# A change to a kernel

A Trainium2 kernel in Tile. Each change is traced through the code before it is run; then its result is given, and at the end why.

## The inputs

From the reference program:

~~~python
D_MODEL = 1024
BATCH = 1
SEQ = 512
DEPTH = 2
ATTN_HEADS_PER_GROUP = 8
ATTN_HEAD_DIM = 128
ATTN_WINDOWS = (128, 512, 2048)
ATTN_DILATIONS = (1, 4, 16)
N_ATTN_GROUPS = 3
ATTN_BLOCK = 128
ROPE_THETA = 500000.0
ROPE_DIM = ATTN_HEAD_DIM // 4
ATTN_QKV_WIDTH = N_ATTN_GROUPS * 3 * ATTN_HEADS_PER_GROUP * ATTN_HEAD_DIM
ATTN_OUT_WIDTH = ATTN_HEADS_PER_GROUP * ATTN_HEAD_DIM
SSM_EXPAND = 2
SSM_D_INNER = SSM_EXPAND * D_MODEL
SSM_HEAD_DIM = 64
SSM_HEADS = SSM_D_INNER // SSM_HEAD_DIM
SSM_STATE = 128
SSM_GROUPS = 8
SSM_CONV = 4
SSM_CHUNK = 128
SSM_CONV_DIM = SSM_D_INNER + 2 * SSM_GROUPS * SSM_STATE
SSM_IN_WIDTH = SSM_D_INNER + SSM_CONV_DIM + SSM_HEADS
D_FF = 2816
FFN_CONV = 3
NORM_EPS = 1e-5
kernel_name = "hybrid_dilated_attn_mamba2_convffn"
_drawn_inputs = setup_inputs
def setup_inputs(seed: int = 0) -> dict:
    key = jax.random.key(seed)
    ks = jax.random.split(key, 20)
    n_attn = (DEPTH + 1) // 2
    n_ssm = DEPTH // 2
    f32 = jnp.float32
    def nrm(k, shape, scale):
        return jax.random.normal(k, shape, dtype=f32) * scale
    u = jax.random.uniform(ks[7], (n_ssm, SSM_HEADS), dtype=f32)
    dt0 = jnp.exp(u * (math.log(0.1) - math.log(0.001)) + math.log(0.001))
    dt0 = jnp.maximum(dt0, 1e-4)
    dt_bias = dt0 + jnp.log(-jnp.expm1(-dt0))
    a_log = jnp.log(jax.random.uniform(ks[8], (n_ssm, SSM_HEADS), dtype=f32, minval=1.0, maxval=16.0))
    return {
        "x": nrm(ks[0], (BATCH, SEQ, D_MODEL), 1.0),
        "mix_norm_w": 1.0 + nrm(ks[1], (DEPTH, D_MODEL), 0.02),
        "attn_w_qkv": nrm(ks[2], (n_attn, D_MODEL, ATTN_QKV_WIDTH), D_MODEL ** -0.5),
        "attn_w_o": nrm(ks[3], (n_attn, ATTN_OUT_WIDTH, D_MODEL), ATTN_OUT_WIDTH ** -0.5),
        "ssm_w_in": nrm(ks[4], (n_ssm, D_MODEL, SSM_IN_WIDTH), D_MODEL ** -0.5),
        "ssm_conv_w": nrm(ks[5], (n_ssm, SSM_CONV, SSM_CONV_DIM), SSM_CONV ** -0.5),
        "ssm_conv_b": nrm(ks[6], (n_ssm, SSM_CONV_DIM), 0.01),
        "ssm_dt_bias": dt_bias,
        "ssm_a_log": a_log,
        "ssm_d": 1.0 + nrm(ks[9], (n_ssm, SSM_HEADS), 0.1),
        "ssm_norm_w": 1.0 + nrm(ks[10], (n_ssm, SSM_D_INNER), 0.02),
        "ssm_w_out": nrm(ks[11], (n_ssm, SSM_D_INNER, D_MODEL), SSM_D_INNER ** -0.5),
        "ffn_norm_w": 1.0 + nrm(ks[12], (DEPTH, D_MODEL), 0.02),
        "ffn_w_up": nrm(ks[13], (DEPTH, D_MODEL, 2 * D_FF), D_MODEL ** -0.5),
        "ffn_conv_w": nrm(ks[14], (DEPTH, FFN_CONV, 2 * D_FF), FFN_CONV ** -0.5),
        "ffn_conv_b": nrm(ks[15], (DEPTH, 2 * D_FF), 0.01),
        "ffn_w_down": nrm(ks[16], (DEPTH, D_FF, D_MODEL), D_FF ** -0.5),
        "final_norm_w": 1.0 + nrm(ks[17], (D_MODEL,), 0.02),
    }
def setup_inputs(seed=0):
    import zlib
    import numpy as np
    out = dict(_drawn_inputs(seed))
    spreads = {}
    factors = {'ssm_conv_b': 5.482, 'ssm_norm_w': 4.131, 'ffn_conv_b': 5.106, 'final_norm_w': 2.876}
    for name, (base, spread) in spreads.items():
        noise = np.random.default_rng([zlib.crc32(name.encode()), seed]).standard_normal(out[name].shape)
        drawn = base * np.exp(spread * noise) if base else spread * noise
        out[name] = __import__('jax').numpy.asarray(drawn.astype(out[name].dtype))
    for name, factor in factors.items():
        out[name] = (out[name] * factor).astype(out[name].dtype)
    return out
~~~

## The kernel

This version passes the check below.

~~~python
import math
from contextlib import ExitStack
import numpy as np
import concourse.bass as bass
import concourse.tile as tile
from concourse import mybir
from concourse._compat import with_exitstack
F32 = mybir.dt.float32
F32R = mybir.dt.float32r
AF = mybir.ActivationFunctionType
ALU = mybir.AluOpType
P = 128
S = 512
D = 1024
KD = D // P
DFF = 2816
NFF = DFF // P
NH = 8
NG = 3
DIL = 4
HD = 128
ROPE = 32
THETA = 500000.0
NSH = 32
NSG = 8
NCH = S // P
EPS = 1e-5
NEG = -1e30
FF_PARTS = ((0, 8), (8, 8), (16, 6))
SSD_PARTS = ((0, 2), (2, 2), (4, 2), (6, 1), (7, 1))
WSO_AT = (0, 4, 8, 12, 14)
C_MIX = 0
C_FFN = C_MIX + 2 * KD
C_FIN = C_FFN + 2 * KD
C_GN = C_FIN + KD
C_SCW = C_GN + 16
C_SCB = C_SCW + 32 * 4
C_FCW = C_SCB + 32
C_FCB = C_FCW + 2 * 44 * 3
C_DSK = C_FCB + 2 * 44
C_DTB = C_DSK + 16
C_ALG = C_DTB + NSH
C_END = C_ALG + NSH
SWAP = [(i + 16) % 32 for i in range(32)]
@with_exitstack
def trunk(ctx: ExitStack, tc: tile.TileContext, A, out):
    nc = tc.nc
    V, SC, G, T = nc.vector, nc.scalar, nc.gpsimd, nc.tensor
    dma = nc.sync.dma_start
    cp = ctx.enter_context(tc.tile_pool(name="cp", bufs=1))
    wr = ctx.enter_context(tc.tile_pool(name="wr", bufs=4))
    wh = ctx.enter_context(tc.tile_pool(name="wh", bufs=4))
    k2 = ctx.enter_context(tc.tile_pool(name="k2", bufs=46))
    sm = ctx.enter_context(tc.tile_pool(name="sm", bufs=4))
    ps = ctx.enter_context(tc.tile_pool(name="ps", bufs=3, space=bass.MemoryType.PSUM))
    att = tc.tile_pool(name="att", bufs=2)
    s3 = att.__enter__()
    def mm_bank(name):
        return ps.tile([P, 512], F32, tag="mm", name=name, bufs=3)
    def aux_bank(name):
        return ps.tile([P, 512], F32, tag="aux", name=name, bufs=3)
    def two_banks(name):
        return ps.tile([P, 1024], F32, tag="S", name=name, bufs=1)
    def t2(name, dtype=F32):
        return k2.tile([P, 512], dtype, tag="t", name=name)
    par = cp.tile([P, C_END], F32, tag="par", name="par")
    ident = cp.tile([P, P], F32, tag="ident", name="ident")
    tri = cp.tile([P, P], F32, tag="tri", name="tri")
    sel_f = cp.tile([64, NSH], F32, tag="self", name="sel_f")
    sel = cp.tile([64, NSH], F32R, tag="sel", name="sel")
    ones = cp.tile([P, P], F32, tag="ones", name="ones")
    mhalf = cp.tile([P, 4], F32, tag="mhalf", name="mhalf")
    xh = [cp.tile([P, S], F32R, tag=f"xh{k}", name=f"xh{k}") for k in range(KD)]
    xl = [cp.tile([P, S], F32R, tag=f"xl{k}", name=f"xl{k}") for k in range(KD)]
    rbc = cp.tile([P, S], F32, tag="rbc", name="rbc")
    rcol = cp.tile([P, 4], F32, tag="rcol", name="rcol")
    dma(par, A["par"])
    V.memset(ones, 1.0)
    V.memset(mhalf, -0.5)
    def col(c):
        return par[:, c : c + 1]
    def load_unit(src, name, n=1024):
        raw = wr.tile([P, 1024], F32, tag="raw", name=f"raw_{name}")
        dma(raw[:, :n], src)
        hi = wh.tile([P, 1024], F32R, tag="hi", name=f"hi_{name}")
        lo = wh.tile([P, 1024], F32R, tag="lo", name=f"lo_{name}")
        SC.copy(hi[:, :n], raw[:, :n])
        V.tensor_tensor(lo[:, :n], raw[:, :n], hi.bitcast(F32)[:, :n], op=ALU.subtract)
        return hi, lo
    def mm3(dst, hi, lo, at, rh, rl, first, last):
        w_h = hi[:, at * P : (at + 1) * P]
        w_l = lo[:, at * P : (at + 1) * P]
        T.matmul(dst, w_h, rh, start=first, stop=False)
        T.matmul(dst, w_h, rl, start=False, stop=False)
        T.matmul(dst, w_l, rh, start=False, stop=last)
    def project(unit, name):
        hi, lo = unit
        t = mm_bank(name)
        for k in range(KD):
            mm3(t, hi, lo, k, xh[k], xl[k], k == 0, k == KD - 1)
        return t
    def prep(k, src, c_w, ssum):
        SC.activation(xh[k], src, AF.Copy, scale=col(c_w + k))
        V.scalar_tensor_tensor(
            xl[k], src, col(c_w + k), xh[k].bitcast(F32), op0=ALU.mult, op1=ALU.subtract
        )
        square(k, src, ssum)
    def square(k, src, ssum):
        if k == 0:
            SC.activation(ssum, src, AF.Square)
        else:
            sq = t2("sq")
            SC.activation(sq, src, AF.Square)
            G.tensor_tensor(ssum, ssum, sq, op=ALU.add)
    def inv_rms(ssum, n, r):
        p = aux_bank("ss")
        for j in range(4):
            T.matmul(p[:, j : j + 1], ssum[:, j * P : (j + 1) * P], ones[:, 0:1], start=True, stop=True)
        ms = sm.tile([P, 4], F32, tag="ms", name="ms")
        V.tensor_scalar(ms, p[:, 0:4], 1.0 / n, EPS, op0=ALU.mult, op1=ALU.add)
        G.tensor_tensor(r, ms, mhalf, op=ALU.pow)
    def along_free(r, name):
        p = aux_bank(name)
        for j in range(4):
            T.matmul(
                p[:, j * P : (j + 1) * P], r[:, j : j + 1].to_broadcast([P, P]), ident,
                start=True, stop=True,
            )
        return p
    def token_scale(ssum):
        inv_rms(ssum, D, rcol)
        p = along_free(rcol, "rb")
        SC.copy(rbc, p)
    ssum = t2("ssum")
    for k in range(KD):
        xp = t2(f"xp{k}")
        dma(xp, A["xp"][k])
        prep(k, xp, C_MIX, ssum)
    dma(ident, A["ident"])
    cr = t2("cr")
    sr = t2("sr")
    dma(cr, A["ropec"])
    dma(sr[0:ROPE, :], A["ropes"])
    masks = []
    for r in range(DIL):
        mk = s3.tile([P, 768], F32, tag="mask", name=f"mask{r}", bufs=4)
        dma(mk, A["mask"][r])
        masks.append(mk)
    token_scale(ssum)
    V.tensor_tensor(cr, cr, rbc, op=ALU.mult)
    V.tensor_tensor(sr[0:ROPE, :], sr[0:ROPE, :], rbc[0:ROPE, :], op=ALU.mult)
    dma(tri, A["tri"])
    dma(sel_f, A["sel"])
    V.tensor_copy(sel, sel_f)
    scale = HD ** -0.5
    oh, ol = [], []
    for h in range(NH):
        q, kk, vt = [], [], []
        for g in range(NG):
            for c, dst in ((0, q), (1, kk)):
                n = f"qk{h}{g}{c}"
                p = project(load_unit(A["wqkv"][(h * NG + g) * 3 + c], n), n)
                t = t2(n)
                V.tensor_tensor(t, p, cr, op=ALU.mult)
                rot = t2("rot" + n)
                V.stream_shuffle(rot[0:ROPE, :], p[0:ROPE, :], SWAP)
                G.tensor_tensor(rot[0:ROPE, :], rot[0:ROPE, :], sr[0:ROPE, :], op=ALU.mult)
                G.tensor_tensor(t[0:ROPE, :], t[0:ROPE, :], rot[0:ROPE, :], op=ALU.add)
                dst.append(t)
            n = f"v{h}{g}"
            p = project(load_unit(A["wqkv"][(h * NG + g) * 3 + 2], n), n)
            t = t2("vT" + n)
            V.tensor_tensor(t, p, rbc, op=ALU.mult)
            pv = aux_bank("pv")
            for j in range(4):
                T.transpose(pv[:, j * P : (j + 1) * P], t[:, j * P : (j + 1) * P], ident)
            vv = t2(n)
            SC.copy(vv, pv)
            vt.append(vv)
        po = aux_bank(f"po{h}")
        for r in range(DIL):
            rs = slice(r * P, (r + 1) * P)
            sc = two_banks("sc")
            T.matmul(sc[:, 0:512], q[0][:, rs], kk[0], start=True, stop=True)
            T.matmul(sc[:, 512:640], q[1][:, rs], kk[1][:, rs], start=True, stop=True)
            T.matmul(sc[:, 640:768], q[2][:, rs], kk[2][:, rs], start=True, stop=True)
            pr = s3.tile([P, 768], F32, tag="pr", name="pr", bufs=2)
            st = sm.tile([P, 4], F32, tag="st", name="st")
            V.tensor_tensor_reduce(
                out=pr, in0=sc[:, 0:768], in1=masks[r], scale=1.0, scalar=NEG * 2,
                op0=ALU.add, op1=ALU.max, accum_out=st[:, 0:1],
            )
            V.tensor_scalar(st[:, 1:2], st[:, 0:1], -scale, None, op0=ALU.mult)
            SC.activation(pr, pr, AF.Exp, bias=st[:, 1:2], scale=scale, accum_out=st[:, 2:3])
            V.reciprocal(st[:, 3:4], st[:, 2:3])
            V.tensor_scalar(pr, pr, st[:, 3:4], None, op0=ALU.mult)
            pt = s3.tile([P, 768], F32, tag="pt", name="pt", bufs=2)
            for a, n in ((0, 4), (4, 2)):
                pp = aux_bank("pp")
                for b in range(n):
                    T.transpose(pp[:, b * P : (b + 1) * P], pr[:, (a + b) * P : (a + b + 1) * P], ident)
                SC.copy(pt[:, a * P : (a + n) * P], pp[:, : n * P])
            for b in range(6):
                v = vt[0][:, b * P : (b + 1) * P] if b < 4 else vt[b - 3][:, rs]
                T.matmul(po[:, rs], v, pt[:, b * P : (b + 1) * P], start=b == 0, stop=b == 5)
        o_h, o_l = t2(f"oh{h}", F32R), t2(f"ol{h}", F32R)
        SC.copy(o_h, po)
        V.tensor_tensor(o_l, po, o_h.bitcast(F32), op=ALU.subtract)
        oh.append(o_h)
        ol.append(o_l)
    att.__exit__(None, None, None)
    lp = ctx.enter_context(tc.tile_pool(name="lp", bufs=1, reuse_waits="tile"))
    xr = [lp.tile([P, S], F32, tag=f"xr{k}", name=f"xr{k}") for k in range(KD)]
    for k in range(KD):
        dma(xr[k], A["xt"][k])
    def natural(ap):
        return ap.rearrange("p (l r) -> p r l", r=DIL)
    ssum = t2("ssum1")
    for m in range(KD):
        hi, lo = load_unit(A["wo"][m], f"wo{m}")
        p = mm_bank(f"wo{m}")
        for h in range(NH):
            mm3(p, hi, lo, h, oh[h], ol[h], h == 0, h == NH - 1)
        V.tensor_tensor(
            natural(xr[m]), natural(xr[m]), p.rearrange("p (r l) -> p r l", r=DIL), op=ALU.add
        )
        prep(m, xr[m], C_FFN, ssum)
    token_scale(ssum)
    def conv(dst, src, c_w, c_b, taps):
        SC.activation(dst, src, AF.Identity, bias=col(c_b), scale=col(c_w + taps - 1))
        for j in range(1, taps):
            V.scalar_tensor_tensor(
                dst[:, j:], src[:, : S - j], col(c_w + taps - 1 - j), dst[:, j:],
                op0=ALU.mult, op1=ALU.add,
            )
    def ffn(layer, done):
        for part, (c0, cn) in enumerate(FF_PARTS):
            gh, gl = [], []
            for c in range(c0, c0 + cn):
                ab = []
                for gu in range(2):
                    i = 2 * c + gu
                    n = f"u{layer}_{i}"
                    p = project(load_unit(A["wup"][layer * 44 + i], n), n)
                    us = t2("us" + n)
                    V.tensor_tensor(us, p, rbc, op=ALU.mult)
                    a = t2("a" + n)
                    conv(a, us, C_FCW + (layer * 44 + i) * 3, C_FCB + layer * 44 + i, 3)
                    ab.append(a)
                SC.activation(ab[0], ab[0], AF.Silu)
                G.tensor_tensor(ab[1], ab[0], ab[1], op=ALU.mult)
                g_h, g_l = t2(f"gh{c}", F32R), t2(f"gl{c}", F32R)
                SC.copy(g_h, ab[1])
                G.tensor_tensor(g_l, ab[1], g_h.bitcast(F32), op=ALU.subtract)
                gh.append(g_h)
                gl.append(g_l)
            for m in range(KD):
                n = cn * P
                i = (layer * len(FF_PARTS) + part) * KD + m
                hi, lo = load_unit(A["wdn"][i][:, :n], f"wd{i}", n)
                p = mm_bank(f"wd{i}")
                for c in range(cn):
                    mm3(p, hi, lo, c, gh[c], gl[c], c == 0, c == cn - 1)
                V.tensor_tensor(xr[m], xr[m], p, op=ALU.add)
                if part == len(FF_PARTS) - 1:
                    done(m)
    ssum_a = t2("ssum2")
    ffn(0, lambda m: prep(m, xr[m], C_MIX + KD, ssum_a))
    token_scale(ssum_a)
    def b3(ap, n):
        return ap.unsqueeze(3).to_broadcast([ap.shape[0], ap.shape[1], ap.shape[2], n])
    p = project(load_unit(A["wdt"], "wdt"), "wdt")
    draw = t2("draw")
    V.tensor_tensor(draw[0:NSH, :], p[0:NSH, :], rbc[0:NSH, :], op=ALU.mult)
    pd = aux_bank("pd")
    for j in range(NCH):
        T.transpose(pd[:, j * NSH : (j + 1) * NSH], draw[0:NSH, j * P : (j + 1) * P], ident[0:NSH, 0:NSH])
    c3 = lambda ap: ap.rearrange("p (c h) -> p c h", c=NCH)
    def cst(name):
        return lp.tile([P, P], F32, tag=name, name=name)
    z, e, s1, sq1, po1, dtt, adt = (cst(n) for n in ("z", "e", "s1", "sq1", "po1", "dtt", "adt"))
    acs, dec, cdec, alg = (cst(n) for n in ("acs", "dec", "cdec", "alg"))
    V.tensor_tensor(
        c3(z), c3(pd[:, 0:P]), par[:, C_DTB : C_DTB + NSH].unsqueeze(1).to_broadcast([P, NCH, NSH]),
        op=ALU.add,
    )
    V.scalar_tensor_tensor(e, z, -1.0, z, op0=ALU.mult, op1=ALU.max)
    SC.activation(e, e, AF.Exp, scale=-1.0)
    V.tensor_scalar(s1, e, 2.0, None, op0=ALU.add)
    V.reciprocal(s1, s1)
    V.tensor_tensor(s1, s1, e, op=ALU.mult)
    V.tensor_tensor(sq1, s1, s1, op=ALU.mult)
    V.tensor_scalar(po1, sq1, 1.0 / 17, None, op0=ALU.mult)
    for i in range(7, 0, -1):
        V.scalar_tensor_tensor(po1, po1, 1.0 / (2 * i + 1), sq1, op0=ALU.add, op1=ALU.mult)
    V.scalar_tensor_tensor(po1, po1, 1.0, s1, op0=ALU.add, op1=ALU.mult)
    V.tensor_scalar(z, z, 0.0, None, op0=ALU.max)
    V.scalar_tensor_tensor(dtt, po1, 2.0, z, op0=ALU.mult, op1=ALU.add)
    SC.activation(alg[:, 0:NSH], par[:, C_ALG : C_ALG + NSH], AF.Exp)
    V.scalar_tensor_tensor(
        c3(adt), c3(dtt), -1.0, alg[:, 0:NSH].unsqueeze(1).to_broadcast([P, NCH, NSH]),
        op0=ALU.mult, op1=ALU.mult,
    )
    pa = aux_bank("pa")
    T.matmul(pa[:, 0:P], tri, adt, start=True, stop=True)
    T.matmul(pa[:, P : 2 * P], ones, adt, start=True, stop=True)
    V.tensor_copy(acs, pa[:, 0:P])
    V.tensor_tensor(dec, pa[:, P : 2 * P], acs, op=ALU.subtract)
    SC.activation(dec, dec, AF.Exp)
    SC.activation(cdec, pa[:, P : 2 * P], AF.Exp)
    pr_ = aux_bank("prow")
    ad2 = lp.tile([P, NCH, 64], F32, tag="ad2", name="ad2")
    V.tensor_copy(ad2[:, :, 0:NSH], c3(adt))
    V.tensor_copy(ad2[:, :, NSH:64], c3(adt))
    for c in range(NCH):
        T.matmul(pr_[0:64, c * P : (c + 1) * P], ad2[:, c, :], tri, start=True, stop=True)
    ar = lp.tile([64, S], F32R, tag="ar", name="ar")
    arh = t2("arh", F32R)
    V.tensor_copy(arh[0:64, :], pr_[0:64, :])
    V.tensor_copy(ar[0:32, :], arh.bitcast(F32)[0:32, :])
    V.tensor_tensor(ar[32:64, :], pr_[32:64, :], arh.bitcast(F32)[32:64, :], op=ALU.subtract)
    dt3, dec3, cd3 = c3(dtt), c3(dec), c3(cdec)
    def ssm_tile(i, c_conv, name):
        p = project(load_unit(A["win"][i], name), name)
        us = t2("us" + name)
        V.tensor_tensor(us, p, rbc, op=ALU.mult)
        if c_conv is None:
            SC.activation(us, us, AF.Silu)
            return us
        a = t2("a" + name)
        conv(a, us, C_SCW + c_conv * 4, C_SCB + c_conv, 4)
        SC.activation(a, a, AF.Silu)
        return a
    def project_group(g, d):
        i = 6 * g
        return [
            lambda: d.update(x0=ssm_tile(i, 2 * g, f"xs{g}0")),
            lambda: d.update(b=ssm_tile(i + 2, 16 + g, f"b{g}")),
            lambda: d.update(c=ssm_tile(i + 3, 24 + g, f"c{g}")),
            lambda: d.update(x1=ssm_tile(i + 1, 2 * g + 1, f"xs{g}1")),
            lambda: d.update(z0=ssm_tile(i + 4, None, f"z{g}0")),
            lambda: d.update(z1=ssm_tile(i + 5, None, f"z{g}1")),
        ]
    two = lambda ap: ap.rearrange("p (h e) -> p h e", h=2)
    v4 = lambda ap, n=NCH: ap.rearrange("p (c h e) -> p c h e", c=n, h=2)
    def scan_group(g, d, ys):
        bt, ct, xs, zs = d["b"], d["c"], (d["x0"], d["x1"]), (d["z0"], d["z1"])
        heads = [slice(4 * g + 2 * x, 4 * g + 2 * x + 2) for x in range(2)]
        xdt, xdd, prev, ee, lm = [], [], [], [], []
        def by_token(x):
            px = aux_bank("px")
            for c in range(NCH):
                T.transpose(px[:, c * P : (c + 1) * P], xs[x][:, c * P : (c + 1) * P], ident)
            t, u = t2("xdt"), t2("xdd")
            V.tensor_tensor(v4(t), v4(px), b3(dt3[:, :, heads[x]], 64), op=ALU.mult)
            V.tensor_tensor(
                v4(u[:, 0:384], 3), v4(t[:, 0:384], 3), b3(dec3[:, 0:3, heads[x]], 64), op=ALU.mult
            )
            xdt.append(t)
            xdd.append(u)
        def states(x):
            pst = aux_bank("pst")
            for c in range(3):
                cs = slice(c * P, (c + 1) * P)
                T.matmul(pst[:, cs], btok[:, cs], xdd[x][:, cs], start=True, stop=True)
            t = t2("prev")
            SC.copy(t[:, 0:P], pst[:, 0:P])
            for c in range(1, 3):
                now, was = slice(c * P, (c + 1) * P), slice((c - 1) * P, c * P)
                V.tensor_tensor(
                    two(t[:, now]), two(t[:, was]),
                    cd3[:, c, heads[x]].unsqueeze(2).to_broadcast([P, 2, 64]), op=ALU.mult,
                )
                V.tensor_tensor(t[:, now], t[:, now], pst[:, now], op=ALU.add)
            prev.append(t)
        def decays(x):
            e_ = t2("ee")
            for hp in range(2):
                h = heads[x].start + hp
                pab = aux_bank("pab")
                T.matmul(pab, sel[:, h : h + 1].to_broadcast([64, P]), ar, start=True, stop=True)
                t = t2("lm")
                for c in range(NCH):
                    cs = slice(c * P, (c + 1) * P)
                    V.tensor_scalar(
                        t[:, cs], pab[:, cs], acs[:, c * NSH + h : c * NSH + h + 1], 0.0,
                        op0=ALU.subtract, op1=ALU.min,
                    )
                half = slice(hp * 64, (hp + 1) * 64)
                SC.activation(e_[half, P:512], pab[half, P:512], AF.Exp)
                SC.activation(t, t, AF.Exp)
                G.tensor_tensor(t, t, cb, op=ALU.mult)
                lm.append(t)
            ee.append(e_)
        def outputs(x):
            py = two_banks("py")
            for c in range(1, NCH):
                T.matmul(
                    py[:, 512 + c * P : 512 + (c + 1) * P], prev[x][:, (c - 1) * P : c * P],
                    ct[:, c * P : (c + 1) * P], start=True, stop=True,
                )
            for hp in range(2):
                for c in range(NCH):
                    cs = slice(c * P, (c + 1) * P)
                    T.matmul(
                        py[hp * 64 : (hp + 1) * 64, cs],
                        xdt[x][:, c * P + hp * 64 : c * P + (hp + 1) * 64], lm[2 * x + hp][:, cs],
                        start=True, stop=True,
                    )
            yt = t2("yt")
            V.tensor_tensor(ee[x][:, P:512], ee[x][:, P:512], py[:, 512 + P : 1024], op=ALU.mult)
            V.scalar_tensor_tensor(
                yt, xs[x], col(C_DSK + 2 * g + x), py[:, 0:512], op0=ALU.mult, op1=ALU.add
            )
            G.tensor_tensor(yt[:, P:512], yt[:, P:512], ee[x][:, P:512], op=ALU.add)
            G.tensor_tensor(yt, yt, zs[x], op=ALU.mult)
            sq = t2("gsq")
            SC.activation(sq, yt, AF.Square)
            return yt, sq
        by_token(0)
        pb = aux_bank("pb")
        for c in range(3):
            T.transpose(pb[:, c * P : (c + 1) * P], bt[:, c * P : (c + 1) * P], ident)
        btok = t2("btok")
        SC.copy(btok[:, 0:384], pb[:, 0:384])
        pc = aux_bank("pc")
        for c in range(NCH):
            cs = slice(c * P, (c + 1) * P)
            T.matmul(pc[:, cs], bt[:, cs], ct[:, cs], start=True, stop=True)
        cb = t2("cb")
        V.tensor_tensor(
            cb.rearrange("p (c i) -> p c i", c=NCH), pc.rearrange("p (c i) -> p c i", c=NCH),
            tri.unsqueeze(1).to_broadcast([P, NCH, P]), op=ALU.mult,
        )
        yield
        decays(0)
        states(0)
        by_token(1)
        yield
        y0, sq0 = outputs(0)
        decays(1)
        states(1)
        yield
        y1, sq1 = outputs(1)
        G.tensor_tensor(sq0, sq0, sq1, op=ALU.add)
        yield
        rg = sm.tile([P, 4], F32, tag="rg", name="rg")
        inv_rms(sq0, 2 * P, rg)
        yield
        prg = along_free(rg, "prg")
        for x, y in enumerate((y0, y1)):
            V.scalar_tensor_tensor(y, y, col(C_GN + 2 * g + x), prg, op0=ALU.mult, op1=ALU.mult)
            y_h, y_l = t2(f"yh{g}{x}", F32R), t2(f"yl{g}{x}", F32R)
            SC.copy(y_h, y)
            V.tensor_tensor(y_l, y, y_h.bitcast(F32), op=ALU.subtract)
            ys.append((y_h, y_l))
    ssum_b = t2("ssum3")
    def write_part(part, ys):
        g0, gn = SSD_PARTS[part]
        kn = 2 * gn
        mu = 8 // kn
        steps = []
        for i in range(KD // mu):
            unit = {}
            def load(unit=unit, i=i):
                n = f"wso{part}{i}"
                unit["w"] = load_unit(A["wso"][WSO_AT[part] + i], n)
            for m2 in range(mu):
                def step(unit=unit, i=i, m2=m2, load=load):
                    if m2 == 0:
                        load()
                    hi, lo = unit["w"]
                    m = mu * i + m2
                    p = mm_bank(f"wso{part}{m}")
                    for c in range(kn):
                        y_h, y_l = ys[2 * g0 + c]
                        mm3(p, hi, lo, m2 * kn + c, y_h, y_l, c == 0, c == kn - 1)
                    V.tensor_tensor(xr[m], xr[m], p, op=ALU.add)
                    if part == len(SSD_PARTS) - 1:
                        prep(m, xr[m], C_FFN + KD, ssum_b)
                steps.append(step)
        return steps
    ys = []
    tiles = [{} for _ in range(NSG)]
    for f in project_group(0, tiles[0]):
        f()
    waiting = []
    for g in range(NSG):
        ahead = project_group(g + 1, tiles[g + 1]) if g + 1 < NSG else []
        fill = []
        n = max(len(ahead), 1)
        share = -(-len(waiting) // n)
        for i in range(n):
            fill.append((ahead[i : i + 1], waiting[i * share : (i + 1) * share]))
        waiting = []
        core = scan_group(g, tiles[g], ys)
        live = True
        for a, w in fill:
            if live:
                live = next(core, StopIteration) is not StopIteration
            for f in a + w:
                f()
        for _ in core:
            pass
        for part, (g0, gn) in enumerate(SSD_PARTS):
            if g == g0 + gn - 1:
                waiting += write_part(part, ys)
    for f in waiting:
        f()
    token_scale(ssum_b)
    ssum_c = t2("ssum4")
    ffn(1, lambda m: square(m, xr[m], ssum_c))
    token_scale(ssum_c)
    for k in range(KD):
        ot = t2("ot")
        V.scalar_tensor_tensor(ot, xr[k], col(C_FIN + k), rbc, op0=ALU.mult, op1=ALU.mult)
        dma(out[k], ot)
def _constants():
    f = np.float32
    t = (np.arange(S).reshape(P, DIL).T).reshape(-1)
    half = ROPE // 2
    inv = (f(THETA) ** (-np.arange(0, ROPE, 2, dtype=f) / f(ROPE))).astype(f)
    ang = (t.astype(f)[:, None] * inv[None, :]).astype(f)
    c, s = np.cos(ang).T.astype(f), np.sin(ang).T.astype(f)
    ropec = np.ones((P, S), f)
    ropec[:half], ropec[half:ROPE] = c, c
    ropes = np.concatenate([-s, s], 0).astype(f)
    mask = np.full((DIL, P, 768), NEG, f)
    l = np.arange(P)
    for r in range(DIL):
        d = (l * DIL + r)[:, None] - t[None, :]
        mask[r, :, 0:512][(d >= 0) & (d <= 128)] = 0
    d = l[:, None] - l[None, :]
    mask[:, :, 512:640][:, (d >= 0)] = 0
    mask[:, :, 640:768][:, (d >= 0) & (d % 4 == 0)] = 0
    tri = (l[:, None] <= l[None, :]).astype(f)
    sel = np.tile(np.eye(NSH, dtype=f), (2, 1))
    return {
        "ropec": ropec, "ropes": ropes, "mask": mask, "ident": np.eye(P, dtype=f),
        "tri": tri, "sel": sel,
    }
def _cols(a):
    return np.asarray(a).reshape(-1, P).T
def _layout(i):
    a = {k: np.asarray(v) for k, v in i.items()}
    f = np.float32
    xt = a["x"].reshape(S, D).T
    xp = xt.reshape(D, P, DIL).transpose(0, 2, 1).reshape(KD, P, S)
    w = {"xt": xt.reshape(KD, P, S), "xp": xp}
    w["wqkv"] = (
        a["attn_w_qkv"][0].reshape(KD, P, NG, 3, NH, HD).transpose(4, 2, 3, 1, 0, 5).reshape(72, P, D)
    )
    w["wo"] = a["attn_w_o"][0].reshape(NH, P, KD, P).transpose(2, 1, 0, 3).reshape(KD, P, D)
    w["wup"] = (
        a["ffn_w_up"].reshape(2, KD, P, 2, NFF, P).transpose(0, 4, 3, 2, 1, 5).reshape(88, P, D)
    )
    dn = a["ffn_w_down"].reshape(2, NFF, P, KD, P)
    wdn = np.zeros((2, len(FF_PARTS), KD, P, 8, P), f)
    for part, (c0, cn) in enumerate(FF_PARTS):
        wdn[:, part, :, :, :cn] = dn[:, c0 : c0 + cn].transpose(0, 3, 2, 1, 4)
    w["wdn"] = wdn.reshape(-1, P, 1024)
    win = a["ssm_w_in"][0]
    tiles = win[:, : 48 * P].reshape(KD, P, 48, P).transpose(2, 1, 0, 3).reshape(48, P, D)
    order = []
    for g in range(NSG):
        order += [16 + 2 * g, 17 + 2 * g, 32 + g, 40 + g, 2 * g, 2 * g + 1]
    w["win"] = tiles[order]
    wdt = np.zeros((KD, P, P), f)
    wdt[:, :, :NSH] = win[:, 48 * P :].reshape(KD, P, NSH)
    w["wdt"] = wdt.transpose(1, 0, 2).reshape(P, D)
    wo = a["ssm_w_out"][0].reshape(NSG, 2, P, KD, P)
    units = []
    for g0, gn in SSD_PARTS:
        kn = 2 * gn
        t = wo[g0 : g0 + gn].reshape(kn, P, kn * KD // 8, 8 // kn, P)
        units.append(t.transpose(2, 1, 3, 0, 4).reshape(-1, P, D))
    w["wso"] = np.concatenate(units, 0)
    par = np.zeros((P, C_END), f)
    par[:, C_MIX:C_FFN] = _cols(a["mix_norm_w"])
    par[:, C_FFN:C_FIN] = _cols(a["ffn_norm_w"])
    par[:, C_FIN:C_GN] = _cols(a["final_norm_w"])
    par[:, C_GN:C_SCW] = _cols(a["ssm_norm_w"])
    par[:, C_SCW:C_SCB] = a["ssm_conv_w"][0].reshape(4, 32, P).transpose(2, 1, 0).reshape(P, -1)
    par[:, C_SCB:C_FCW] = _cols(a["ssm_conv_b"])
    fo = lambda t: t.reshape(t.shape[:-1] + (2, NFF, P))
    par[:, C_FCW:C_FCB] = fo(a["ffn_conv_w"]).transpose(4, 0, 3, 2, 1).reshape(P, -1)
    par[:, C_FCB:C_DSK] = fo(a["ffn_conv_b"]).transpose(3, 0, 2, 1).reshape(P, -1)
    par[:, C_DSK:C_DTB] = _cols(np.repeat(a["ssm_d"][0], 64))
    par[:, C_DTB:C_ALG] = a["ssm_dt_bias"]
    par[:, C_ALG:C_END] = a["ssm_a_log"]
    w["par"] = par
    return w
def kernel(**inputs):
    import concourse.bacc as bacc
    from concourse.bass_utils import run_bass_kernel_spmd
    arrays = {**_layout(inputs), **_constants()}
    nc = bacc.Bacc("TRN2", target_bir_lowering=False, num_devices=1)
    feed, aps = {}, {}
    for name, a in arrays.items():
        a = np.ascontiguousarray(a)
        feed[f"in_{name}"] = a
        aps[name] = nc.dram_tensor(f"in_{name}", a.shape, mybir.dt.from_np(a.dtype), kind="ExternalInput").ap()
    out = nc.dram_tensor("out", (KD, P, S), F32, kind="ExternalOutput").ap()
    with tile.TileContext(nc, schedule_with_timeline_sim=True) as tc:
        trunk(tc, aps, out)
    r = run_bass_kernel_spmd(nc, [feed], core_ids=[0])
    return np.ascontiguousarray(np.asarray(r.results[0]["out"]).reshape(D, S).T).reshape(1, S, D)
~~~

## The check

Each version is built for the chip and then run in the instruction-level simulator with its race detector on. The run must end, and the outputs must be finite and agree with the reference within bounds. A version can fail by a data race, a semaphore race, a deadlock, NaN or inf, wrong values, a read of memory that it has not written, or a refusal by the build. The simulator fills memory that was never written with NaN and refuses most reads of bytes that still belong to an earlier tile. Tile gives a tile its slot at its first write; tiles of one tag take their slots in the order in which the code first writes them, while other ready work may be reordered; a deadlock over slots is found when the kernel is built.

## Change 1, to the kernel above

~~~diff
--- before.py
+++ after.py
@@ -74,18 +74,20 @@
     xl = [cp.tile([P, S], F32R, tag=f"xl{k}", name=f"xl{k}") for k in range(KD)]
     rbc = cp.tile([P, S], F32, tag="rbc", name="rbc")
     rcol = cp.tile([P, 4], F32, tag="rcol", name="rcol")
-    dma(par, A["par"])
+    dma(par[:, :C_FFN], A["par"][:, :C_FFN])
     V.memset(ones, 1.0)
     V.memset(mhalf, -0.5)
     def col(c):
         return par[:, c : c + 1]
-    def load_unit(src, name, n=1024):
+    def load_unit(src, name, n=1024, pieces=1):
         raw = wr.tile([P, 1024], F32, tag="raw", name=f"raw_{name}")
-        dma(raw[:, :n], src)
         hi = wh.tile([P, 1024], F32R, tag="hi", name=f"hi_{name}")
         lo = wh.tile([P, 1024], F32R, tag="lo", name=f"lo_{name}")
-        SC.copy(hi[:, :n], raw[:, :n])
-        V.tensor_tensor(lo[:, :n], raw[:, :n], hi.bitcast(F32)[:, :n], op=ALU.subtract)
+        for i in range(pieces):
+            s = slice(i * n // pieces, (i + 1) * n // pieces)
+            dma(raw[:, s], src[:, s])
+            SC.copy(hi[:, s], raw[:, s])
+            V.tensor_tensor(lo[:, s], raw[:, s], hi.bitcast(F32)[:, s], op=ALU.subtract)
         return hi, lo
     def mm3(dst, hi, lo, at, rh, rl, first, last):
         w_h = hi[:, at * P : (at + 1) * P]
@@ -93,12 +95,32 @@
         T.matmul(dst, w_h, rh, start=first, stop=False)
         T.matmul(dst, w_h, rl, start=False, stop=False)
         T.matmul(dst, w_l, rh, start=False, stop=last)
-    def project(unit, name):
-        hi, lo = unit
+    early = {}
+    def project(src, name):
+        if name in early:
+            return early.pop(name)
+        hi, lo = load_unit(src, name)
         t = mm_bank(name)
         for k in range(KD):
             mm3(t, hi, lo, k, xh[k], xl[k], k == 0, k == KD - 1)
         return t
+    def norm_and_project(ssum, srcs):
+        units = [(load_unit(src, name), mm_bank(name), name) for src, name in srcs]
+        def part(i, ks):
+            (hi, lo), t, _ = units[i]
+            for k in ks:
+                mm3(t, hi, lo, k, xh[k], xl[k], k == 0, k == KD - 1)
+        part(0, range(KD - 1))
+        part(1, range(KD - 1))
+        part(0, [KD - 1])
+        part(1, [KD - 1])
+        inv_rms(ssum, D, rcol)
+        part(2, range(4))
+        p = along_free(rcol, "rb")
+        SC.copy(rbc, p)
+        part(2, range(4, KD))
+        for _, t, name in units:
+            early[name] = t
     def prep(k, src, c_w, ssum):
         SC.activation(xh[k], src, AF.Copy, scale=col(c_w + k))
         V.scalar_tensor_tensor(
@@ -112,10 +134,13 @@
             sq = t2("sq")
             SC.activation(sq, src, AF.Square)
             G.tensor_tensor(ssum, ssum, sq, op=ALU.add)
-    def inv_rms(ssum, n, r):
+    def inv_rms(ssum, n, r, more=None):
         p = aux_bank("ss")
         for j in range(4):
-            T.matmul(p[:, j : j + 1], ssum[:, j * P : (j + 1) * P], ones[:, 0:1], start=True, stop=True)
+            js = slice(j * P, (j + 1) * P)
+            T.matmul(p[:, j : j + 1], ssum[:, js], ones[:, 0:1], start=True, stop=more is None)
+            if more is not None:
+                T.matmul(p[:, j : j + 1], more[:, js], ones[:, 0:1], start=False, stop=True)
         ms = sm.tile([P, 4], F32, tag="ms", name="ms")
         V.tensor_scalar(ms, p[:, 0:4], 1.0 / n, EPS, op0=ALU.mult, op1=ALU.add)
         G.tensor_tensor(r, ms, mhalf, op=ALU.pow)
@@ -127,16 +152,63 @@
                 start=True, stop=True,
             )
         return p
-    def token_scale(ssum):
-        inv_rms(ssum, D, rcol)
-        p = along_free(rcol, "rb")
-        SC.copy(rbc, p)
+    def down(n, load, ms, operand, kn, done):
+        held = None
+        def finish():
+            m, p, hi, lo, at = held
+            mm3(p, hi, lo, at + kn - 1, *operand(kn - 1), kn == 1, True)
+            done(m, p)
+        for m in ms:
+            hi, lo, at = load(m)
+            p = mm_bank(f"{n}{m}")
+            for c in range(kn - 1):
+                mm3(p, hi, lo, at + c, *operand(c), c == 0, False)
+            if held:
+                finish()
+            held = (m, p, hi, lo, at)
+        finish()
+    vt = {}
+    def v_steps(g, half, pieces=1):
+        state = {}
+        def step(u):
+            n = f"v{g}{half}"
+            if u == 0:
+                state["p"] = [mm_bank(f"{n}{j}") for j in range(3)] + [aux_bank(f"{n}3")]
+            hi, lo = load_unit(A["wv"][(g * 2 + half) * 4 + u], f"{n}{u}", pieces=pieces if u == 0 else 1)
+            for j in range(4):
+                js = slice(j * P, (j + 1) * P)
+                for b in range(2):
+                    k = 2 * u + b
+                    bs = slice(b * 512, (b + 1) * 512)
+                    p = state["p"][j]
+                    T.matmul(p, xh[k][:, js], hi[:, bs], start=k == 0, stop=False)
+                    T.matmul(p, xl[k][:, js], hi[:, bs], start=False, stop=False)
+                    T.matmul(p, xh[k][:, js], lo[:, bs], start=False, stop=k == KD - 1)
+            if u == 3:
+                tiles = []
+                for j in range(4):
+                    v = t2(f"{n}_{j}")
+                    SC.activation(v, state["p"][j], AF.Copy, scale=rcol[:, j : j + 1])
+                    tiles.append(v)
+                vt[g, half] = tiles
+        return [lambda u=u: step(u) for u in range(4)]
     ssum = t2("ssum")
-    for k in range(KD):
-        xp = t2(f"xp{k}")
-        dma(xp, A["xp"][k])
-        prep(k, xp, C_MIX, ssum)
-    dma(ident, A["ident"])
+    first = v_steps(0, 0, 2)
+    with tc.manual_schedule(engines={mybir.EngineType.SP}):
+        for k in range(KD):
+            xp = t2(f"xp{k}")
+            dma(xp, A["xp"][k])
+            prep(k, xp, C_MIX, ssum)
+            if k % 2 == 0 and k < 6:
+                first[k // 2]()
+        dma(ident, A["ident"])
+        dma(par[:, C_FFN:], A["par"][:, C_FFN:])
+    inv_rms(ssum, D, rcol)
+    first[3]()
+    for f in v_steps(1, 0):
+        f()
+    rb = along_free(rcol, "rb")
+    SC.copy(rbc, rb)
     cr = t2("cr")
     sr = t2("sr")
     dma(cr, A["ropec"])
@@ -146,39 +218,35 @@
         mk = s3.tile([P, 768], F32, tag="mask", name=f"mask{r}", bufs=4)
         dma(mk, A["mask"][r])
         masks.append(mk)
-    token_scale(ssum)
     V.tensor_tensor(cr, cr, rbc, op=ALU.mult)
     V.tensor_tensor(sr[0:ROPE, :], sr[0:ROPE, :], rbc[0:ROPE, :], op=ALU.mult)
     dma(tri, A["tri"])
     dma(sel_f, A["sel"])
     V.tensor_copy(sel, sel_f)
+    for f in v_steps(2, 0):
+        f()
+    qk = {}
+    def qk_step(h, g, c):
+        n = f"qk{h}{g}{c}"
+        p = project(A["wqk"][(h * NG + g) * 2 + c], n)
+        t = t2(n)
+        V.tensor_tensor(t, p, cr, op=ALU.mult)
+        rot = t2("rot" + n)
+        V.stream_shuffle(rot[0:ROPE, :], p[0:ROPE, :], SWAP)
+        G.tensor_tensor(rot[0:ROPE, :], rot[0:ROPE, :], sr[0:ROPE, :], op=ALU.mult)
+        G.tensor_tensor(t[0:ROPE, :], t[0:ROPE, :], rot[0:ROPE, :], op=ALU.add)
+        qk[h, g, c] = t
+    def qk_steps(h):
+        return [lambda g=g, c=c: qk_step(h, g, c) for g in range(NG) for c in range(2)]
     scale = HD ** -0.5
     oh, ol = [], []
-    for h in range(NH):
-        q, kk, vt = [], [], []
-        for g in range(NG):
-            for c, dst in ((0, q), (1, kk)):
-                n = f"qk{h}{g}{c}"
-                p = project(load_unit(A["wqkv"][(h * NG + g) * 3 + c], n), n)
-                t = t2(n)
-                V.tensor_tensor(t, p, cr, op=ALU.mult)
-                rot = t2("rot" + n)
-                V.stream_shuffle(rot[0:ROPE, :], p[0:ROPE, :], SWAP)
-                G.tensor_tensor(rot[0:ROPE, :], rot[0:ROPE, :], sr[0:ROPE, :], op=ALU.mult)
-                G.tensor_tensor(t[0:ROPE, :], t[0:ROPE, :], rot[0:ROPE, :], op=ALU.add)
-                dst.append(t)
-            n = f"v{h}{g}"
-            p = project(load_unit(A["wqkv"][(h * NG + g) * 3 + 2], n), n)
-            t = t2("vT" + n)
-            V.tensor_tensor(t, p, rbc, op=ALU.mult)
-            pv = aux_bank("pv")
-            for j in range(4):
-                T.transpose(pv[:, j * P : (j + 1) * P], t[:, j * P : (j + 1) * P], ident)
-            vv = t2(n)
-            SC.copy(vv, pv)
-            vt.append(vv)
+    def attend(h):
+        q, kk = ([qk[h, g, c] for g in range(NG)] for c in range(2))
+        half = h // 4
+        es = slice(h % 4 * P, (h % 4 + 1) * P)
+        prs, pts = {}, {}
         po = aux_bank(f"po{h}")
-        for r in range(DIL):
+        def scores(r):
             rs = slice(r * P, (r + 1) * P)
             sc = two_banks("sc")
             T.matmul(sc[:, 0:512], q[0][:, rs], kk[0], start=True, stop=True)
@@ -194,20 +262,59 @@
             SC.activation(pr, pr, AF.Exp, bias=st[:, 1:2], scale=scale, accum_out=st[:, 2:3])
             V.reciprocal(st[:, 3:4], st[:, 2:3])
             V.tensor_scalar(pr, pr, st[:, 3:4], None, op0=ALU.mult)
+            prs[r] = pr
+        def by_key(r):
             pt = s3.tile([P, 768], F32, tag="pt", name="pt", bufs=2)
             for a, n in ((0, 4), (4, 2)):
                 pp = aux_bank("pp")
                 for b in range(n):
-                    T.transpose(pp[:, b * P : (b + 1) * P], pr[:, (a + b) * P : (a + b + 1) * P], ident)
+                    T.transpose(pp[:, b * P : (b + 1) * P], prs[r][:, (a + b) * P : (a + b + 1) * P], ident)
                 SC.copy(pt[:, a * P : (a + n) * P], pp[:, : n * P])
+            pts[r] = pt
+        def values(r):
+            rs = slice(r * P, (r + 1) * P)
             for b in range(6):
-                v = vt[0][:, b * P : (b + 1) * P] if b < 4 else vt[b - 3][:, rs]
-                T.matmul(po[:, rs], v, pt[:, b * P : (b + 1) * P], start=b == 0, stop=b == 5)
+                v = vt[0, half][b] if b < 4 else vt[b - 3, half][r]
+                T.matmul(po[:, rs], v[:, es], pts[r][:, b * P : (b + 1) * P], start=b == 0, stop=b == 5)
+        for r in range(DIL + 2):
+            if r >= 2:
+                values(r - 2)
+            if 1 <= r <= DIL:
+                by_key(r - 1)
+            if r < DIL:
+                scores(r)
+            if r < DIL + 1:
+                yield
         o_h, o_l = t2(f"oh{h}", F32R), t2(f"ol{h}", F32R)
         SC.copy(o_h, po)
         V.tensor_tensor(o_l, po, o_h.bitcast(F32), op=ALU.subtract)
         oh.append(o_h)
         ol.append(o_l)
+    def weave(core, stages, fill):
+        done = 0
+        for i in range(stages):
+            next(core, None)
+            until = -(-len(fill) * (i + 1) // stages)
+            for f in fill[done:until]:
+                f()
+            done = until
+    wo_held = {}
+    def wo_first(m):
+        hi, lo = load_unit(A["wo"][m], f"wo{m}")
+        p = mm_bank(f"wo{m}")
+        for h in range(NH - 1):
+            mm3(p, hi, lo, h, oh[h], ol[h], h == 0, False)
+        wo_held[m] = (hi, lo, p)
+    for f in qk_steps(0):
+        f()
+    for h in range(NH):
+        if h < NH - 1:
+            fill = qk_steps(h + 1)
+            if 1 <= h <= 3:
+                fill += v_steps(h - 1, 1)
+        else:
+            fill = [lambda m=m: wo_first(m) for m in range(3)]
+        weave(attend(h), DIL + 2, fill)
     att.__exit__(None, None, None)
     lp = ctx.enter_context(tc.tile_pool(name="lp", bufs=1, reuse_waits="tile"))
     xr = [lp.tile([P, S], F32, tag=f"xr{k}", name=f"xr{k}") for k in range(KD)]
@@ -217,15 +324,14 @@
         return ap.rearrange("p (l r) -> p r l", r=DIL)
     ssum = t2("ssum1")
     for m in range(KD):
-        hi, lo = load_unit(A["wo"][m], f"wo{m}")
-        p = mm_bank(f"wo{m}")
-        for h in range(NH):
-            mm3(p, hi, lo, h, oh[h], ol[h], h == 0, h == NH - 1)
+        if m not in wo_held:
+            wo_first(m)
+        hi, lo, p = wo_held[m]
+        mm3(p, hi, lo, NH - 1, oh[-1], ol[-1], False, True)
         V.tensor_tensor(
             natural(xr[m]), natural(xr[m]), p.rearrange("p (r l) -> p r l", r=DIL), op=ALU.add
         )
         prep(m, xr[m], C_FFN, ssum)
-    token_scale(ssum)
     def conv(dst, src, c_w, c_b, taps):
         SC.activation(dst, src, AF.Identity, bias=col(c_b), scale=col(c_w + taps - 1))
         for j in range(1, taps):
@@ -241,7 +347,7 @@
                 for gu in range(2):
                     i = 2 * c + gu
                     n = f"u{layer}_{i}"
-                    p = project(load_unit(A["wup"][layer * 44 + i], n), n)
+                    p = project(A["wup"][layer * 44 + i], n)
                     us = t2("us" + n)
                     V.tensor_tensor(us, p, rbc, op=ALU.mult)
                     a = t2("a" + n)
@@ -254,22 +360,24 @@
                 G.tensor_tensor(g_l, ab[1], g_h.bitcast(F32), op=ALU.subtract)
                 gh.append(g_h)
                 gl.append(g_l)
-            for m in range(KD):
-                n = cn * P
+            n = cn * P
+            def load(m):
                 i = (layer * len(FF_PARTS) + part) * KD + m
-                hi, lo = load_unit(A["wdn"][i][:, :n], f"wd{i}", n)
-                p = mm_bank(f"wd{i}")
-                for c in range(cn):
-                    mm3(p, hi, lo, c, gh[c], gl[c], c == 0, c == cn - 1)
+                return (*load_unit(A["wdn"][i][:, :n], f"wd{i}", n), 0)
+            def add(m, p):
                 V.tensor_tensor(xr[m], xr[m], p, op=ALU.add)
                 if part == len(FF_PARTS) - 1:
                     done(m)
+            down(f"wd{layer}{part}", load, range(KD), lambda c: (gh[c], gl[c]), cn, add)
+    def up_first(layer):
+        return [(A["wup"][layer * 44 + i], f"u{layer}_{i}") for i in range(3)]
+    norm_and_project(ssum, up_first(0))
     ssum_a = t2("ssum2")
     ffn(0, lambda m: prep(m, xr[m], C_MIX + KD, ssum_a))
-    token_scale(ssum_a)
+    norm_and_project(ssum_a, [(A["wdt"], "wdt"), (A["win"][0], "xs00"), (A["win"][2], "b0")])
     def b3(ap, n):
         return ap.unsqueeze(3).to_broadcast([ap.shape[0], ap.shape[1], ap.shape[2], n])
-    p = project(load_unit(A["wdt"], "wdt"), "wdt")
+    p = project(A["wdt"], "wdt")
     draw = t2("draw")
     V.tensor_tensor(draw[0:NSH, :], p[0:NSH, :], rbc[0:NSH, :], op=ALU.mult)
     pd = aux_bank("pd")
@@ -321,7 +429,7 @@
     V.tensor_tensor(ar[32:64, :], pr_[32:64, :], arh.bitcast(F32)[32:64, :], op=ALU.subtract)
     dt3, dec3, cd3 = c3(dtt), c3(dec), c3(cdec)
     def ssm_tile(i, c_conv, name):
-        p = project(load_unit(A["win"][i], name), name)
+        p = project(A["win"][i], name)
         us = t2("us" + name)
         V.tensor_tensor(us, p, rbc, op=ALU.mult)
         if c_conv is None:
@@ -344,7 +452,7 @@
     two = lambda ap: ap.rearrange("p (h e) -> p h e", h=2)
     v4 = lambda ap, n=NCH: ap.rearrange("p (c h e) -> p c h e", c=n, h=2)
     def scan_group(g, d, ys):
-        bt, ct, xs, zs = d["b"], d["c"], (d["x0"], d["x1"]), (d["z0"], d["z1"])
+        bt, ct, xs = d["b"], d["c"], (d["x0"], d["x1"])
         heads = [slice(4 * g + 2 * x, 4 * g + 2 * x + 2) for x in range(2)]
         xdt, xdd, prev, ee, lm = [], [], [], [], []
         def by_token(x):
@@ -413,7 +521,7 @@
                 yt, xs[x], col(C_DSK + 2 * g + x), py[:, 0:512], op0=ALU.mult, op1=ALU.add
             )
             G.tensor_tensor(yt[:, P:512], yt[:, P:512], ee[x][:, P:512], op=ALU.add)
-            G.tensor_tensor(yt, yt, zs[x], op=ALU.mult)
+            V.tensor_tensor(yt, yt, d[f"z{x}"], op=ALU.mult)
             sq = t2("gsq")
             SC.activation(sq, yt, AF.Square)
             return yt, sq
@@ -442,7 +550,7 @@
         states(1)
         yield
         y1, sq1 = outputs(1)
-        G.tensor_tensor(sq0, sq0, sq1, op=ALU.add)
+        V.tensor_tensor(sq0, sq0, sq1, op=ALU.add)
         yield
         rg = sm.tile([P, 4], F32, tag="rg", name="rg")
         inv_rms(sq0, 2 * P, rg)
@@ -459,61 +567,58 @@
         g0, gn = SSD_PARTS[part]
         kn = 2 * gn
         mu = 8 // kn
-        steps = []
-        for i in range(KD // mu):
-            unit = {}
-            def load(unit=unit, i=i):
-                n = f"wso{part}{i}"
-                unit["w"] = load_unit(A["wso"][WSO_AT[part] + i], n)
-            for m2 in range(mu):
-                def step(unit=unit, i=i, m2=m2, load=load):
-                    if m2 == 0:
-                        load()
-                    hi, lo = unit["w"]
-                    m = mu * i + m2
-                    p = mm_bank(f"wso{part}{m}")
-                    for c in range(kn):
-                        y_h, y_l = ys[2 * g0 + c]
-                        mm3(p, hi, lo, m2 * kn + c, y_h, y_l, c == 0, c == kn - 1)
-                    V.tensor_tensor(xr[m], xr[m], p, op=ALU.add)
-                    if part == len(SSD_PARTS) - 1:
-                        prep(m, xr[m], C_FFN + KD, ssum_b)
-                steps.append(step)
-        return steps
+        units = {}
+        def step(m):
+            i, at = divmod(m, mu)
+            if i not in units:
+                units[i] = load_unit(A["wso"][WSO_AT[part] + i], f"wso{part}{i}")
+            hi, lo = units[i]
+            p = mm_bank(f"wso{part}{m}")
+            for c in range(kn):
+                mm3(p, hi, lo, at * kn + c, *ys[2 * g0 + c], c == 0, c == kn - 1)
+            V.tensor_tensor(xr[m], xr[m], p, op=ALU.add)
+            if part == len(SSD_PARTS) - 1:
+                prep(m, xr[m], C_FFN + KD, ssum_b)
+        return [lambda m=m: step(m) for m in range(KD)]
     ys = []
     tiles = [{} for _ in range(NSG)]
-    for f in project_group(0, tiles[0]):
+    groups = [project_group(g, tiles[g]) for g in range(NSG)]
+    for f in groups[0]:
         f()
-    waiting = []
+    write = [write_part(i, ys) for i in range(len(SSD_PARTS))]
     for g in range(NSG):
-        ahead = project_group(g + 1, tiles[g + 1]) if g + 1 < NSG else []
-        fill = []
-        n = max(len(ahead), 1)
-        share = -(-len(waiting) // n)
-        for i in range(n):
-            fill.append((ahead[i : i + 1], waiting[i * share : (i + 1) * share]))
-        waiting = []
-        core = scan_group(g, tiles[g], ys)
-        live = True
-        for a, w in fill:
-            if live:
-                live = next(core, StopIteration) is not StopIteration
-            for f in a + w:
-                f()
-        for _ in core:
-            pass
-        for part, (g0, gn) in enumerate(SSD_PARTS):
-            if g == g0 + gn - 1:
-                waiting += write_part(part, ys)
-    for f in waiting:
+        fill = list(groups[g + 1]) if g < NSG - 1 else []
+        if g in (2, 4):
+            fill += write[g // 2 - 1]
+        if g == NSG - 2:
+            fill = fill[:4]
+        if g == NSG - 1:
+            fill = groups[g][4:] + write[2] + write[3]
+        weave(scan_group(g, tiles[g], ys), 6, fill)
+    for f in write[4]:
         f()
-    token_scale(ssum_b)
+    norm_and_project(ssum_b, up_first(1))
     ssum_c = t2("ssum4")
-    ffn(1, lambda m: square(m, xr[m], ssum_c))
-    token_scale(ssum_c)
+    last = {}
+    def finish(m):
+        if m < KD - 1:
+            square(m, xr[m], ssum_c)
+        else:
+            last["sq"] = t2("sq")
+            SC.activation(last["sq"], xr[m], AF.Square)
+        w = t2(f"xw{m}")
+        SC.activation(w, xr[m], AF.Copy, scale=col(C_FIN + m))
+        last[m] = w
+    ffn(1, finish)
+    inv_rms(ssum_c, D, rcol, last["sq"])
+    p = along_free(rcol, "rb")
+    SC.copy(rbc, p)
     for k in range(KD):
         ot = t2("ot")
-        V.scalar_tensor_tensor(ot, xr[k], col(C_FIN + k), rbc, op0=ALU.mult, op1=ALU.mult)
+        if k % 3 == 1:
+            G.tensor_tensor(ot, last[k], rbc, op=ALU.mult)
+        else:
+            V.tensor_tensor(ot, last[k], p, op=ALU.mult)
         dma(out[k], ot)
 def _constants():
     f = np.float32
@@ -547,8 +652,10 @@
     xt = a["x"].reshape(S, D).T
     xp = xt.reshape(D, P, DIL).transpose(0, 2, 1).reshape(KD, P, S)
     w = {"xt": xt.reshape(KD, P, S), "xp": xp}
-    w["wqkv"] = (
-        a["attn_w_qkv"][0].reshape(KD, P, NG, 3, NH, HD).transpose(4, 2, 3, 1, 0, 5).reshape(72, P, D)
+    qkv = a["attn_w_qkv"][0].reshape(KD, P, NG, 3, NH, HD)
+    w["wqk"] = qkv[:, :, :, :2].transpose(4, 2, 3, 1, 0, 5).reshape(48, P, D)
+    w["wv"] = (
+        qkv[:, :, :, 2].reshape(4, 2, P, NG, 2, 512).transpose(3, 4, 0, 2, 1, 5).reshape(24, P, D)
     )
     w["wo"] = a["attn_w_o"][0].reshape(NH, P, KD, P).transpose(2, 1, 0, 3).reshape(KD, P, D)
     w["wup"] = (
~~~

### Trace

1. The hunks in order.
 - `par` loads in two DMAs split at `C_FFN`; `load_unit` gains `pieces`, slicing `raw`/`hi`/`lo`.
 - `project` takes a source and an `early` dict; `norm_and_project` uses three units and three `mm` banks.
 - `inv_rms` gains `more`, a second accumulating matmul on each column of one `aux` bank.
 - `token_scale` goes; `down` delays each unit's last chunk; `v_steps` uses three `mm` banks and one `aux` bank and makes token-major values from `xh`/`xl` as stationary operands.
 - The opening loop runs under `tc.manual_schedule(engines={SP})` and weaves `first[...]` between the `prep` calls; `ident` and the rest of `par` load there.
 - `qk_step`, `attend` as a generator, `weave` and `wo_first` replace the head loop.
 - `ffn` uses `down`; the state-space part takes `z` from `d` late and redistributes `write_part`.
 - The end scales `xr` early into `xw` tiles; `wqkv` becomes `wqk` and `wv`.

2. `par`. Before the second DMA, `col` reads only `C_MIX + k`, with k 0..7. `C_FFN` is 16, so these columns lie in the first DMA. `C_MIX + KD` (8..15) is covered as well.

3. `load_unit` with `pieces=2`, n=1024: slices 0:512 and 512:1024 cover the tile. With `pieces=1` the slice is 0:n, which is the old behaviour.

4. Opening loop, run by hand. `first = v_steps(0, 0, 2)` holds four steps. Inside the loop: `prep(k, xp, C_MIX, ssum)`, then `if k % 2 == 0 and k < 6: first[k // 2]()`. Within `step(u)`: `k = 2 * u + b` for b in 0, 1, then `T.matmul(p, xh[k][:, js], hi[:, bs], start=k == 0, stop=False)` and the same with `xl[k]`.
 - Trip k=0: `prep(0)` writes `xh[0]` and `xl[0]`. `first[0]()` runs u=0, which reads chunks 0 and 1.
 - Trip k=2: `first[1]()` reads chunks 2 and 3, after `prep(2)`.
 - Trip k=4: `first[2]()` reads chunks 4 and 5, after `prep(4)`.
 - After the loop: `first[3]()` reads 6 and 7, both written.

5. Who writes `xh[1]` before the k=0 trip's read? The tiles are made by `cp.tile([P, S], F32R, tag=f"xh{k}", ...)` with nothing written into them. Their only writers are the two instructions in `prep`: `SC.activation(xh[k], ...)` and `V.scalar_tensor_tensor(xl[k], ...)`. `prep(1)` is called on trip k=1, after `first[0]()` has already issued its matmuls on `xh[1]` and `xl[1]`. The same holds for `xh[3]` on trip 2 and `xh[5]` on trip 4.

6. Could scheduling rescue it? Dependencies come from the order in which the code issues accesses. A read issued before the write gives a write-after-read edge, so `prep(1)` is held behind the matmul rather than the reverse. `manual_schedule` names only the SP engine, and no printed line adds an edge from `prep(1)` to that matmul. The `cp` pool has one slot for each tag, and no earlier tile carries tag `xh1`, so there is no older valid content under that name. The read is of bytes that the kernel has not written, on every schedule.

7. Remaining places, briefly. `wv`: reshape (4, 2, P, NG, 2, 512) with transpose (3, 4, 0, 2, 1, 5) gives (g, half, u, P, b, 512), matching `(g * 2 + half) * 4 + u`. `wqk` gives 8·3·2 = 48 units, matching its index.

8. `aux` slots for h=1..3: the fill has 10 entries, and `until` runs 2, 4, 5, 7, 9, 10, so the value steps are indices 6..9, after all six `qk` projections. They hold three `mm` banks while no other `mm` user is issued. In `aux` the live tiles are `po`, the value bank and one `pp`: three of three slots, and `pp` frees after its copy.

9. `k2` slots at h=3 after five fills: `v` 12+8, q/k 12, `oh`/`ol` 6, `cr`/`sr` 2, that is 40 plus a `rot`, under 46. By the last stage the current head's q/k are released.

10. `inv_rms` with `more`: would the start on column j+1 spoil column j? The Trainium skill's PSUM page says that a first matmul clears the written bits of the whole bank over its quadrants. Column j's second matmul is issued before column j+1's start, and matmuls complete in program order on TensorE, so column j is already complete.

11. `early` names: `u{layer}_0..2` match `ffn`'s names; `wdt`, `xs00` and `b0` match `win` indices 0 and 2. Three held banks are freed by the first consumers before a fourth projection needs one.

12. State-space: at g=6 the fill is x0, b, c, x1 of group 7; z0 and z1 come first in the g=7 fill, at stage 0, and `outputs(0)` reads `d["z0"]` at stage 2. `write[3]` needs group 6, complete by then. `scan_group` has five yields, so six stages exhaust it. `prep` in `write[4]` overwrites `xh` after the last projection.

13. Ranking. The one fault found is the matmul reading `xh[1]`/`xl[1]` before any write. It is the first real work of the kernel and does not depend on timing. Since memory starts as NaN, the NaN would spread through the values if the read were let through, but the unwritten read comes first. The forecast is a read of memory never written.

Verdict before the run: it reads memory that it has not written, or goes out of bounds (chance of passing: 3 in 100).

### Result

The version read memory that it had not written, or went out of bounds.

~~~text
RuntimeError: Attempt to read data for sbuf tensor xh1_84 (id: 14) accessed memory that's uninitialized
~~~

## Why change 1 failed

Another version passed the same check. Against the failing version:

~~~diff
--- before.py
+++ after.py
@@ -170,11 +170,15 @@
     vt = {}
     def v_steps(g, half, pieces=1):
         state = {}
+        n = f"v{g}{half}"
+        def load(u):
+            if u not in state:
+                state[u] = load_unit(A["wv"][(g * 2 + half) * 4 + u], f"{n}{u}", pieces=pieces)
+            return state[u]
         def step(u):
-            n = f"v{g}{half}"
             if u == 0:
                 state["p"] = [mm_bank(f"{n}{j}") for j in range(3)] + [aux_bank(f"{n}3")]
-            hi, lo = load_unit(A["wv"][(g * 2 + half) * 4 + u], f"{n}{u}", pieces=pieces if u == 0 else 1)
+            hi, lo = load(u)
             for j in range(4):
                 js = slice(j * P, (j + 1) * P)
                 for b in range(2):
@@ -191,21 +195,23 @@
                     SC.activation(v, state["p"][j], AF.Copy, scale=rcol[:, j : j + 1])
                     tiles.append(v)
                 vt[g, half] = tiles
-        return [lambda u=u: step(u) for u in range(4)]
+        return load, [lambda u=u: step(u) for u in range(4)]
     ssum = t2("ssum")
-    first = v_steps(0, 0, 2)
+    load, first = v_steps(0, 0, 2)
     with tc.manual_schedule(engines={mybir.EngineType.SP}):
         for k in range(KD):
             xp = t2(f"xp{k}")
             dma(xp, A["xp"][k])
             prep(k, xp, C_MIX, ssum)
-            if k % 2 == 0 and k < 6:
+            if k % 2 == 0:
+                load(k // 2)
+            elif k < 7:
                 first[k // 2]()
         dma(ident, A["ident"])
         dma(par[:, C_FFN:], A["par"][:, C_FFN:])
     inv_rms(ssum, D, rcol)
     first[3]()
-    for f in v_steps(1, 0):
+    for f in v_steps(1, 0)[1]:
         f()
     rb = along_free(rcol, "rb")
     SC.copy(rbc, rb)
@@ -223,7 +229,7 @@
     dma(tri, A["tri"])
     dma(sel_f, A["sel"])
     V.tensor_copy(sel, sel_f)
-    for f in v_steps(2, 0):
+    for f in v_steps(2, 0)[1]:
         f()
     qk = {}
     def qk_step(h, g, c):
@@ -311,7 +317,7 @@
         if h < NH - 1:
             fill = qk_steps(h + 1)
             if 1 <= h <= 3:
-                fill += v_steps(h - 1, 1)
+                fill += v_steps(h - 1, 1)[1]
         else:
             fill = [lambda m=m: wo_first(m) for m in range(3)]
         weave(attend(h), DIL + 2, fill)
~~~

`step(u)` consumes two chunks, `k = 2 * u + b` with b = 0 and 1, but the loop guard `if k % 2 == 0 and k < 6: first[k // 2]()` runs it on the even trip, when only the first of the two is ready. On trip 0, `first[0]()` issues the three matmuls on `xh[0]`/`xl[0]` for j = 0, then `T.matmul(p, xh[k][:, js], hi[:, bs], ...)` with k = 1. The only writer of `xh[1]` is `prep(1)`, called a trip later. Tile derives dependencies from the order of accesses, so `prep(1)` is placed after that read. The message names `xh1_84`. Trips 2 and 4 repeat the mistake with chunks 3 and 5.

In the repair, the even trips only call `load(k // 2)`, and `elif k < 7: first[k // 2]()` runs the matmuls on trips 1, 3 and 5, after `prep` has written both chunks. `first[3]()` stays after the loop. This is a cure, because every read now follows its write.

The deciding rule, that a read must follow the write it needs, comes from the code and the message. A chip would be harmed too, by the code's order: TensorE would multiply leftover SBUF bytes into the value projection. That was not run.

The trace in hindsight. The forecast was right, for the real cause. Steps 4 to 6 decided it: step 4 found that trip 0 reads chunks 0 and 1, step 5 found that only `prep(1)` writes `xh[1]`, and step 6 showed that the later write cannot be moved ahead of the read. Recounted: the fill cut-offs 2, 4, 5, 7, 9, 10, the 40 `k2` tiles, the 48 `wqk` units and the five yields all hold. The message reports an uninitialized read of `xh1_84`. No second fault was named.

To carry over. When a producer loop is interleaved with steps that each consume several of its items, list the highest index each step reads and check that its call comes after that item's write in code order. Tile orders a read issued too early before the write, not after it.
